# A change to a kernel

A Trainium2 kernel in raw Bass. Each change is traced through the code before it is run; then its result is given, and at the end why.

## The inputs

From the reference program:

~~~python
D_MODEL = 1024
BATCH = 1
SEQ = 128
DEPTH = 2
DEC_BATCH = 1
DEC_SEQ = 512
PAST_LEN = 128
GRID_W = 64
N_MIXERS = 2
N_MLA_LAYERS = (DEPTH + 1) // 2
N_NAT_LAYERS = DEPTH // 2
MLA_HEADS = 16
MLA_NOPE_DIM = 64
MLA_ROPE_DIM = 32
MLA_V_DIM = 64
MLA_Q_LORA = 384
MLA_KV_LORA = 256
MLA_IN_DIM = MLA_Q_LORA + MLA_KV_LORA + MLA_ROPE_DIM
MLA_SCALE = (MLA_NOPE_DIM + MLA_ROPE_DIM) ** -0.5
ROPE_THETA = 10000.0
NAT_HEADS = 16
NAT_HEAD_DIM = D_MODEL // NAT_HEADS
NAT_SCALE = NAT_HEAD_DIM ** -0.5
WIN_H = 8
WIN_W = 16
Q_COLS = WIN_W
K_COLS = 2 * WIN_W
N_COL_BLOCKS = GRID_W // Q_COLS
N_EXPERTS = 16
N_GROUPS = 4
EXPERTS_PER_GROUP = N_EXPERTS // N_GROUPS
TOPK_GROUPS = 1
TOP_K = 2
D_EXPERT = 256
Q_BLOCK = 128
NORM_EPS = 1e-6
NEG_INF = -1e30
kernel_name = 'hybrid_mla_natten_grouped_moe_diffusion_step'
~~~

The reference program's inputs, by name, type and shape:

~~~text
x_prompt: float32 [1, 128, 1024]
x_sample: float32 [1, 512, 1024]
cache_mla_ckv: float32 [1, 1, 128, 256]
cache_mla_krope: float32 [1, 1, 128, 32]
cache_nat_k: float32 [1, 1, 128, 16, 64]
cache_nat_v: float32 [1, 1, 128, 16, 64]
c: float32 [1, 1024]
c_ctx: float32 [1024]
w_ada: float32 [2, 1024, 6144]
b_ada: float32 [2, 6144]
norm_mix: float32 [2, 1024]
norm_ffn: float32 [2, 1024]
norm_final: float32 [1024]
mla_w_in: float32 [1, 1024, 672]
mla_q_norm: float32 [1, 384]
mla_w_uq: float32 [1, 384, 1536]
mla_kv_norm: float32 [1, 256]
mla_w_ukv: float32 [1, 256, 2048]
mla_w_o: float32 [1, 1024, 1024]
nat_w_qkv: float32 [1, 1024, 3072]
nat_rpb: float32 [1, 16, 15, 31]
nat_w_o: float32 [1, 1024, 1024]
w_router: float32 [1024, 16]
router_bias: float32 [16]
moe_w_gate: float32 [2, 16, 1024, 256]
moe_w_up: float32 [2, 16, 1024, 256]
moe_w_down: float32 [2, 16, 256, 1024]
~~~

## The kernel

This version passes the check below. Parts that the changes do not touch are left out, as marked.

~~~python
from contextlib import ExitStack
import numpy as np
import concourse.bass as bass
from concourse import mybir
F32 = mybir.dt.float32
I32 = mybir.dt.int32
U32 = mybir.dt.uint32
ALU = mybir.AluOpType
ACT = mybir.ActivationFunctionType
AXX = mybir.AxisListType.X
P = 128
D = 1024
KD = D // P
# ... lines 14 to 17 left out
GRID_W, ROWS = 64, 8
# ... lines 19 to 21 left out
QL, KVL = 384, 256
# ... lines 23 to 28 left out
LOCAL = 256
# ... lines 30 to 33 left out
TLEN = TOEP * 8
# ... lines 35 to 58 left out
def constants():
# ... lines 60 to 65 left out
    for n, (q0, k0) in enumerate(((0, 0), (48, 32))):
# ... lines 67 to 98 left out
def build(nc, a, o):
    with ExitStack() as ctx:
# ... lines 101 to 105 left out
        X = sb("resid", NT * D)
        W = sb("weights", 3 * 4096)
        HT = sb("ht", KD * TOK)
        R = sb("rows", 6 * D)
# ... lines 110 to 123 left out
        PS = ctx.enter_context(nc.psum_tensor("PS", [P, 8 * 512], F32))
# ... lines 125 to 128 left out
        def x_(t):
            return X[:, t * D:(t + 1) * D]
        def row(i):
            return R[:, i * D:(i + 1) * D]
        def w_place(slot, n):
            return R[:, 0:n] if slot == 3 else X[:, 0:n] if slot == 4 else W[:, slot * 4096:slot * 4096 + n]
        def w_(slot, k, n):
            return w_place(slot, k * n).rearrange("p (k n) -> p k n", k=k)
# ... lines 137 to 141 left out
        def bank(b, n=512, at=0):
# ... lines 143 to 145 left out
        HB = [big(7296 + i * D, D) for i in range(NT)]
        HM = [big(5120 + i * D, D) for i in range(NT)]
# ... lines 148 to 173 left out
        gatT = big(12416, D, KD)
# ... lines 175 to 177 left out
        yb = [big(13568 + i * D, D) for i in range(2)]
        grow = big(512, D)
# ... lines 180 to 194 left out
        zero = big(3400, D)
# ... lines 196 to 205 left out
        gfin = HT[:, 4096:4096 + D]
        at_token = big(2304, NT * P)
        def part_at(l, t):
            at = (0, 2, 4, 6, (6, 0)[l])[t] * 512
            return PS[:, at:at + D]
        modD = nc.dram_tensor("modrows", [DEPTH, 2, 6 * D], F32).ap()
        toepD = nc.dram_tensor("toeplitz", [H, 2 * ROWS, TLEN], F32).ap()
        hD, xD = ([nc.dram_tensor(f"{n}rows{l}", [TOK + 2 * P, D], F32).ap() for l in range(DEPTH)] for n in "hx")
        s_const, s_x, s_vec, s_par, s_ck = (sem(n) for n in ("const_in", "x_in", "vec_in", "gains_and_router_in", "mlacache_in"))
# ... lines 215 to 219 left out
        n_sd, n_rs, n_ha, n_hd, n_tr, n_ta, n_td = (sem(f"norm_{n}") for n in (
# ... lines 221 to 229 left out
        def turned(norm, halves):
            return {"m0": 0, "f0": NT, "m1": 3 * NT, "f1": 4 * NT}[norm] + halves
        def plain(norm, tiles):
            return ("m0", "m1", "fin").index(norm) * NT + tiles
        def hrow(norm, tiles):
            return STORED.index(norm) * NT + tiles
        x_rdy = sem("x_ready")
        r_ab = sem("rows_in")
        r_g = sem("gates_in")
        m_acc = sem("ada_sums_on_dve")
        m_mm, m_b, m_cp, m_st, m_tr, m_md = (sem(f"ada_{n}") for n in ("products", "bias_in", "rows", "stored", "transposed", "columns"))
        w_in = [sem(f"w_in{i}") for i in range(5)]
        w_half = sem("w_in3_second_half")
        g_mm, g_ea, g_ed = (sem(f"products_{x}") for x in ("done", "taken_act", "taken_dve"))
        AT_MM = {"win": 0, "uq": 10, "wo0": 42, "vproj": 52, "wo1": 62}
        AT_EA = {"win": 0, "uq": 5, "vproj": 21}
        AT_ED = {"win": 0, "uq": 5, "wo0": 21, "vproj": 31, "wo1": 32}
        l_sd, l_rs, l_n, l_tr, l_ta, l_td, l_rope, l_qr, k_rc = (sem(n) for n in (
            "lat_sqrt", "lat_rstd", "lat_normed", "lat_transposed", "lat_T_act", "lat_T_dve",
            "k_rope_ready", "q_rope_ready", "krope_copied"))
        a_s, a_mx, a_ex, a_ri, a_pt, a_pa, a_pd, a_pv, a_o, a_rc = (sem(f"att_{n}") for n in (
            "scores", "max", "exp", "rinv", "pT", "pT_act", "pT_dve", "pv", "oT", "rinv_column"))
        k_mm, k_ea, k_ed, q_mm, q_ea = (sem(n) for n in ("kT_done", "kT_act", "kT_dve", "qT_done", "qT_act"))
        ORDER = (CTX, 0, 1, 2, 3)
        NW = H // 2 * NT
        QK = tuple(range(8, 16)) + tuple(range(8))
        ADA_QK = (2, 4, 6, 9, 11)
# ... lines 257 to 267 stand in the diff
        b_ok = sem("bias_masked")
        qk_mm, qk_ea = sem("qkT_done"), sem("qkT_act")
        kc_in, kc_tr, kc_ta = sem("natcache_in"), sem("kc_ko_transposed"), sem("kcT_kout_act")
        ko_out = sem("kout_stored")
        vs_in = sem("v_shifted")
        rr_lt, rr_lc, rr_lg, rr_sg, rr_m, rr_cnt, rr_tot, rr_tab, rr_hot, rr_info = (sem(n) for n in (
            "logitsT_parts", "logitsT_copied", "logits", "scores", "choice", "ranks", "shift_logits_and_choices_summed", "tile_table", "first_slots", "first_info"))
        rr_ls = sem("logits_scaled")
        u_in = [sem(f"expert_gateup_in{i}") for i in range(5)]
        d_in = [sem(f"expert_down_in{i}") for i in range(4)]
        DNS = (4, 4, 3, 3)
        e_gw, e_dw, e_gi, e_ys = ([[sem(f"moe{l}_{n}{i}") for i in range(2)] for l in range(DEPTH)] for n in (
            "gateup_in", "down_in", "rows_in", "y_stored"))
        e_tab, e_next = ([sem(f"moe{l}_{n}") for l in range(DEPTH)] for n in ("tables_ready", "last_tiles_moved"))
        c_in = [sem(f"x_back{t}") for t in range(NT)]
        e_sel = sem("last_slots_in_token_order")
        c_part, c_sum = sem("last_rows_in_token_order"), sem("x_summed")
        (e_tr, e_ta, e_td, e_gu, e_sg, e_ga, e_ac, e_at, e_ae, e_dn, e_gr, e_yd) = (
            [sem(f"moe{l}_{n}") for l in range(DEPTH)] for n in (
                "rowsT", "rowsT_act", "rowsT_dve", "gateup", "sigmoid", "silu", "acts", "actsT", "actsT_sbuf",
                "down", "gate_rows", "y_rows"))
        s_out = sem("outputs")
        e_gate = sem("gather_may_start")
        FRONT = (0, 2, 1, 3)
        LOADS = [[("ada", 0, FRONT[0]), ("ada", 0, FRONT[1]), ("win", 0, 0), ("ada", 0, FRONT[2]), ("win", 0, 1), ("ada", 0, FRONT[3]), ("uq", 0, 0), ("uq", 0, 1), ("ukv", 0, 0)]
                 + [("ada", 0, j) for j in range(4, 12)] + [("wo0", 0, 0), ("wo0", 0, 1)] + [("ada", 1, j) for j in range(4)],
                 [("ada", 1, 4), ("qkv", 0, 4), ("qkv", 0, 5), ("ada", 1, 5), ("ada", 1, 6), ("qkv", 0, 2), ("qkv", 0, 3), ("ada", 1, 7), ("ada", 1, 8),
# ... lines 295 to 315 left out
        def w_slot(what, l=0, j=0):
            g = 0 if (what, l, j) in LOADS[0] else 1
            n = LOADS[g].index((what, l, j))
            return SLOTS_[g][n], w_rank(g, n)
        def products_done(what, l, j):
            if what == "ada" and l and j > 4:
                return m_acc, 16 * (j - 4)
            if what == "ada":
                return m_mm, l * 12 + (FRONT.index(j) if l * 12 + j < 4 else j) + 1
# ... lines 325 to 331 left out
        def last_in(slot, g, n):
            every = [(i, x) for y in range(2) for i, x in zip(SLOTS_[y], LOADS[y])]
            return [x for i, x in every[:n + g * len(SLOTS_[0])] if i == slot][-1]
        def w_wait(eng, what, l=0, j=0):
            slot, r = w_slot(what, l, j)
            eng.wait_ge(w_in[slot], 16 * (r + 1))
            return slot
        def mla_blocks(w, par):
            n = blocks_of(0, w) + par
            dst = PTm[w % 2][:, par * 640:par * 640 + n * P].rearrange("p (c r n) -> p c r n", r=2, n=64)
            src = PS[:, (4 + 2 * par) * 512:(6 + 2 * par) * 512].rearrange("p (r c n) -> p c r n", r=2, n=64)
            return dst, src[:, 0:n]
        def nat_blocks(w, r):
            n = 2 * blocks_of(1, w) + 1
            dst = PTn[w % 2][:, 0:n * P].rearrange("p (c r n) -> p c r n", r=2, n=64)[:, :, r]
            return dst, bank(4 + r, n * 64).rearrange("p (c n) -> p c n", n=64)
        def rinv_row(l, w):
            n = blocks_of(l, w)
            return PTm[w % 2][:, 640 + n * P:768 + n * P] if l == 0 else PTn[w % 2][:, n * P:(n + 1) * P]
        def rinv_spread(l, w):
            at = 108 + 2 * (w % 2)
            dst = spread_rinv[l][:, w % 2 * P:(w % 2 + 1) * P].rearrange("p (x n) -> p x n", x=2)
            return dst, st[:, at:at + 2].unsqueeze(2).to_broadcast([P, 2, 64])
        def out_bank(t, j):
            return 0 if (t, j) == (0, 0) else 4 + j
        def qk_bank(n):
            return (2, 0)[n % 2] if n < 14 else (4, 6)[n % 2]
        def parts_done(l, t):
            return NT * l + t + 1 + l
        def pv_at(l, w):
            return PS[:, PV:PV + P] if l == 0 else bank(6 + w % 2, P)
        block = ctx.enter_context(nc.Block())
        @block.sync
        def _(sp):
            sp.dma_start(vecs[0:16, :], a["cond"]).then_inc(s_vec, 16)
            sp.dma_start(const[:, 0:384], a["const"][:, 0:384]).then_inc(s_const, 16)
            def static_load(g, n):
                src = source(*LOADS[g][n])
# ... lines 370 to 391 stand in the diff
            def bias_in_head(h):
                for v in range(3):
                    off = (h * 2 + (v == 1)) * ROWS * TLEN + (TOEP - 32 - TSTART[v]) * ROWS
                    src = bass.AP(toepD.tensor, off, [[ROWS, 16], [TLEN, ROWS], [1, LOCAL]])
                    sp.dma_start(biasb[h % 4][:, v, P:], src).then_inc(b_in[h % 4], 16)
            for l in range(DEPTH):
                def load_gu(n):
                    b = n % 5
                    sp.dma_start(GU[b], a["gu"][l][EXPERT[n]]).then_inc(u_in[b], 16)
                def load_dn(n):
                    b = n % 4
                    sp.dma_start(DN[b], a["down"][l][EXPERT[n]]).then_inc(d_in[b], 16)
                def static_done(slot):
                    return products_done(*last_in(slot, l, len(LOADS[l])))
                if l == 1:
                    for h in range(4, H, 2):
                        sp.wait_ge(a_mx, 2 * NW + 10 * (h // 2 - 1))
                        bias_in_head(h)
                        bias_in_head(h + 1)
                    sp.wait_ge(a_o, 2 * NW)
                    sp.wait_ge(r_g, 96 + 64)
                    sp.wait_ge(r_ab, 80 * 2)
                    load_gu(0)
                    load_gu(1)
                    load_gu(3)
                sp.wait_ge(*static_done(2))
# ... lines 418 to 458 left out
                if l == 0:
                    sp.wait_ge(c_in[2], 16)
                    for n in range(2, len(LOADS[1])):
# ... lines 462 to 471 left out
        def _(pool):
# ... lines 473 to 477 left out
            def spread(dst, l, cond, m, sm):
                pool.dma_start(dst, bass.AP(modD.tensor, ((l * 2 + cond) * 48 + m) * P, [[0, P], [1, D]])).then_inc(sm, 16)
# ... lines 480 to 506 left out
            for v, (d0, d1) in enumerate(((0, 31), (7, 23))):
# ... lines 508 to 516 left out
            pool.wait_ge(g_mm, AT_MM["win"] + 1)
# ... lines 518 to 524 left out
            pool.wait_ge(g_ea, AT_EA["win"] + 5)
            pool.wait_ge(g_ed, AT_ED["win"] + 5)
            pool.dma_start(o["krope"], lat[:, CTX, QL + KVL:IN_DIM]).then_inc(s_out, 16)
            def rotate(src, dst, t, nh):
# ... lines 529 to 531 left out
                x1, x2 = src[:, :, :, 0, :], src[:, :, :, 1, :]
# ... lines 533 to 548 left out
            pool.wait_ge(g_ea, AT_EA["uq"] + 10)
# ... lines 550 to 562 left out
            def attention_1():
# ... lines 564 to 569 left out
                def bias_masks(h):
                    pool.wait_ge(b_in[h % 4], 48 * (h // 4 + 1) + 16)
                    for n, v in enumerate((0, 2)):
# ... lines 573 to 581 left out
                for j in range(2):
                    pool.wait_ge(g_ea, AT_EA["vproj"] + 9)
# ... lines 584 to 592 left out
            for l in range(DEPTH):
# ... lines 594 to 629 left out
                if l == 1:
                    pool.wait_ge(rr_lg, NT * 2)
                    pool.dma_start(gfin, bass.AP(a["gfin"].tensor, 0, [[0, P], [1, D]])).then_inc(r_ab, 16)
# ... lines 633 to 648 left out
                    pool.nop().then_inc(e_gate, 1)
                    pool.wait_ge(e_tr[l], i * 2 + (STAT + 2))
                    pool.nop().then_inc(e_gate, 1)
                    rows_of(last_token(4), 0)
                    for j in range(2):
                        pool.wait_ge(e_yd[l], i * 2 + (STAT + j))
                        pool.wait_ge(e_ys[l][1 - j], landed + (0, 16)[j])
                        pool.nop().then_inc(e_gate, 1)
                        add_rows(last_token(j), j)
        @block.tensor
        def _(pe):
            def transpose(dst, src, n=P):
                return pe.transpose(dst, src, const[0:n, C_ID:C_ID + n])
            def transpose_halves(dst, src, at):
                for r in range(2):
                    rows = slice(64 * r, 64 * r + 64)
                    ins = pe.transpose(dst[:, at + 512 * r:at + 512 * r + 64], src[rows], const[rows, C_ID + 64 * r:C_ID + 64 * r + 64])
                return ins
            def ada(l, j):
                i = l * 12 + (FRONT.index(j) if l * 12 + j < 4 else j)
                if i >= 2:
                    pe.wait_ge(m_cp, i if i <= 16 else i - 1)
                if i == 3:
                    pe.wait_ge(m_md, col_rank(i))
                if 13 <= i < 16:
                    pe.wait_ge(m_md, col_rank(i))
# ... lines 675 to 682 stand in the diff
                ins.then_inc(m_mm, 1)
            def ada_summed(j):
                i = 12 + j
                pe.wait_ge(m_cp, i - 1)
                pe.wait_ge(m_acc, 16 * (i - 16))
                for c in range(2):
                    pick = const[:, C_PICK + c:C_PICK + c + 2]
                    for g in range(4):
                        ins = pe.matmul(PS[32 * g:32 * g + 2, ada_out_at(i):ada_out_at(i) + P], pick,
                                        acc[c][:, g * P:(g + 1) * P], start=(c == 0), stop=(c == 1))
                ins.then_inc(m_mm, 1)
            def mod_transpose(i):
                pe.wait_ge(m_cp, i + 1)
                if col_rank(i) >= 2:
                    pe.wait_ge(m_md, col_rank(i) - 1)
                transpose(PS[:, mod_at(i):mod_at(i) + P], modrow[:, :]).then_inc(m_tr, 1)
            def x_transposes(s, t):
                pe.wait_ge(n_ha, plain(s, t + 1))
                if t >= 2:
                    pe.wait_ge(n_ta, hcol(s, t - 1))
                    pe.wait_ge(n_td, hcol(s, t - 1))
                b = 2 * (t % 2)
                for c in range(KD):
                    ins = transpose(bank(b, P, c * P), HM[t][:, c * P:(c + 1) * P])
                ins.then_inc(n_tr, 1)
            def first_transposes(t, ks=range(KD)):
# ... lines 709 to 716 stand in the diff
                if KD - 1 in ks:
                    ins.then_inc(n_tr, 1)
            def row_transposes(l, t, j):
                s = f"f{l}"
                pe.wait_ge(x_rdy, 2 * hrow(s, t) + j + 1)
                if t:
                    pe.wait_ge(n_td if j else n_ta, hcol(s, t))
                for c in range(4 * j, 4 * j + 4):
                    ins = transpose(bank(0, P, c * P), x_(t)[:, c * P:(c + 1) * P])
                ins.then_inc(n_tr, 1)
            def logit_parts(l, t):
                s = f"f{l}"
                pe.wait_ge(n_ta, hcol(s, t + 1))
                pe.wait_ge(n_td, hcol(s, t + 1))
                if t == 0:
                    pe.wait_ge(rr_tot, 2 * l + 1)
                    pe.wait_ge(rr_m, (NT + 1) * l + 1)
                at = 3 * 512 + t % 2 * P
                for k in range(2):
                    for g in range(4):
                        n = 2 * g + k
                        ins = pe.matmul(PS[32 * g:32 * g + E, at:at + P], wrf[:, t // CTX, n], hT[:, n, t * P:(t + 1) * P],
                                        start=(k == 0), stop=(k == 1))
                ins.then_inc(rr_lt, 1)
            def logits(l, t):
                pe.wait_ge(rr_lc, NT * l + t + 1)
# ... lines 743 to 774 left out
                        if t == 0:
                            pe.wait_ge(g_ed, AT_ED[f"wo{l}"] + 2 * NT - 1 + b)
                        for c in range(4):
                            k = 4 * b + c
                            ins = pe.matmul(bank(4 + b, P, c * P), HB[t][:, k * P:(k + 1) * P], hot[0][:, t, :],
                                            start=(t == 0 and c == 0), stop=(t == NT - 1 and c == 3))
                return ins
            def first_tokens(l):
                pe.wait_ge(rr_hot, 7 * l + 6)
                for t in range(NT):
                    ins = pe.matmul(bank(6, 1), hot[1][:, t, :], pay2[:, t:t + 1], start=(t == 0), stop=(t == NT - 1))
                ins.then_inc(rr_cnt, 1)
            def gemm_unit(name, u, n, ks, lhs, rhs, done=None):
                if name == "vproj" and u >= 4:
                    pe.wait_ge(g_ea, AT_EA[name] + u - 2)
                elif u >= 2:
                    if u % 2 == 0:
                        pe.wait_ge(g_ea, AT_EA[name] + u // 2)
                    else:
                        pe.wait_ge(g_ed, AT_ED[name] + u // 2)
                for k in range(ks):
                    ins = pe.matmul(bank(4 + u % 2, n), lhs(k), rhs(k), start=(k == 0), stop=(k == ks - 1))
                ins.then_inc(g_mm, 1)
            def lat_transposes(n):
                t = (0, 1, 2, 3, None, 4)[n]
                if t is None:
                    pe.wait_ge(s_ck, 32)
# ... lines 802 to 808 stand in the diff
                    pe.wait_ge(l_td, n - 1)
                b = 2 * (n % 2)
                if t is not None:
                    for c in range(3):
                        transpose(bank(b, P, c * P), lat[:, t, c * P:(c + 1) * P])
                for c in range(2):
                    src = lat[:, t, QL + c * P:QL + (c + 1) * P] if t is not None else ckc[:, c * P:(c + 1) * P]
                    ins = transpose(bank(b + 1, P, c * P), src)
                ins.then_inc(l_tr, 1)
            pe.wait_ge(s_const, 16)
            pe.wait_ge(s_vec, 16)
            pe.transpose(bank(5, 16), vecs[0:16, :], const[0:16, C_ID:C_ID + 16]).then_inc(s_vt, 1)
            pe.wait_ge(s_cond, 1)
# ... lines 822 to 834 stand in the diff
                if 0 in ks:
                    pe.wait_ge(n_ta, 2 * t + 1)
                    pe.wait_ge(n_td, 2 * t + 1)
                if KD // 2 in ks:
                    pe.wait_ge(n_ta, 2 * NT + (1, 1, 2, 2, 3)[t])
                    pe.wait_ge(n_td, 2 * NT + (1, 1, 2, 2, 3)[t])
                for k in ks:
                    ins = pe.matmul(bank(win_bank(u), 336), hT[:, k, t * P:(t + 1) * P], win[j][:, k, :], start=(k == 0), stop=(k == KD - 1))
# ... lines 843 to 852 stand in the diff
            w_wait(pe, "win", 0, 1)
            win_steps(2, lower)
            mod_transpose(2)
            ada(0, FRONT[3])
# ... lines 857 to 862 stand in the diff
            pe.wait_ge(g_ea, AT_EA["win"] + 1)
            pe.wait_ge(g_ed, AT_ED["win"] + 1)
            win_steps(7, range(KD))
            lat_transposes(1)
            win_steps(8, range(KD))
            lat_transposes(2)
            pe.wait_ge(g_ea, AT_EA["win"] + 4)
            win_steps(9, range(KD))
            lat_transposes(3)
            for j in range(2):
                w = w_(w_wait(pe, "uq", 0, j), 3, 768)
                for n in range(2):
                    for t in range(NT):
                        u = (j * 2 + n) * NT + t
                        if u == 0:
                            pe.wait_ge(g_ea, AT_EA["win"] + 5)
                            pe.wait_ge(g_ed, AT_ED["win"] + 5)
                        if u <= 4:
                            pe.wait_ge(l_ta, t + 1)
                        gemm_unit("uq", u, 384, 3, lambda k: cqT[:, k, t * P:(t + 1) * P], lambda k: w[:, k, n * 384:(n + 1) * 384])
                        if u == 1:
                            lat_transposes(4)
                        if u == 2:
                            lat_transposes(5)
                        if u == 13:
                            pe.wait_ge(l_rope, 1)
                            pe.wait_ge(l_ta, 5)
# ... lines 890 to 915 left out
            def mla_between(w):
                p, i = divmod(w, NT)
                if w == 0:
                    pe.wait_ge(g_ea, AT_EA["uq"] + 16)
# ... lines 920 to 986 left out
            def out_step(l, t, j, k):
                slot = w_wait(pe, f"wo{l}", 0, j) if (t, k) == (0, 0) else w_slot(f"wo{l}", 0, j)[0]
                if j == 0 and t < CTX and k == KD - 1:
                    pe.wait_ge(a_o, NW * (l + 1) - 3 + t)
                return pe.matmul(bank(out_bank(t, j)), OT[:, k, t * P:(t + 1) * P], w_(slot, KD, 512)[:, k, :], start=(k == 0), stop=(k == KD - 1))
# ... lines 992 to 1010 left out
            def out_projection(l):
# ... lines 1012 to 1016 left out
                for t in range(NT):
                    for j in range(2):
# ... lines 1019 to 1033 left out
                        if j == 0 and t:
                            if l == 0:
                                mod_transpose(11 + t)
# ... lines 1037 to 1138 left out
            for u, (t, j) in enumerate(WIN):
                if u == 2:
                    wv.append(w_(w_wait(pe, "qkv", 0, 5), KD, 512))
                pe.wait_ge(n_ta, hcol("m1", t + 1))
                pe.wait_ge(n_td, hcol("m1", t + 1))
# ... lines 1144 to 1157 left out
            def nat_scores(w):
# ... lines 1159 to 1165 left out
                half = [slice(64 * par, 64 * par + 64) for par in range(2)]
                if t < CTX:
                    for par in range(2):
                        pe.matmul(bank(at + par, LOCAL), qT[half[par], p, t * P:(t + 1) * P], kT[half[par], p, KEY0[t]:KEY0[t] + LOCAL],
                                  start=True, stop=True)
                for par in range(2):
                    lhs = qT[half[par], p, t * P:(t + 1) * P]
                    if t < CTX:
                        ins = pe.matmul(bank(at + par, P, LOCAL), lhs, kcT[half[par], p, :], start=True, stop=True)
                    else:
                        ins = pe.matmul(bank(at + par, P), lhs, kT[half[par], p, 512:640], start=True, stop=True)
                    ins.then_inc(a_s, 1)
            for n, u in enumerate(QK):
# ... lines 1179 to 1184 left out
                if n == 14:
                    pe.wait_ge(kc_ta, 2)
                    pe.wait_ge(g_ea, AT_EA["vproj"] + 9)
# ... lines 1188 to 1220 left out
            def nat_pv(w):
# ... lines 1222 to 1229 left out
                for c, v in enumerate(vals):
# ... lines 1231 to 1258 left out
            for n in range(2):
                ins = pe.matmul(part_at(1, 4)[:, n * 512:(n + 1) * 512], ident, x_(4)[:, n * 512:(n + 1) * 512], start=False, stop=True)
            ins.then_inc(c_part, 1)
        @block.scalar
        def _(act):
# ... lines 1264 to 1268 left out
            def rms(s, t):
                i = NORMS.index(s)
                ss, sd = (st[:, n + 5 * i:n + 5 * i + 5] for n in (0, 25))
                src = part_at(1, t) if s == "fin" and t == NT - 1 else x_(t)
                link(act.activation((HM if s == "m1" else HB)[t], src, ACT.Square, accum_out=ss[:, t:t + 1]))
                act.activation(sd[:, t:t + 1], ss[:, t:t + 1], ACT.Sqrt, scale=1.0 / D, bias=const[:, C_EPS:C_EPS + 1]).then_inc(n_sd, 1)
            def warm(func):
                act.activation(st[:, 140:141], const[:, C_EPS:C_EPS + 1], func)
            def f_stage(l):
# ... lines 1278 to 1281 left out
                def columns(t):
                    act.wait_ge(n_tr, turned(s, 2 * t + 1))
                    act.activation(hT[:, 0:4, t * P:(t + 1) * P], bank(0).rearrange("p (c n) -> p c n", c=4), ACT.Copy).then_inc(n_ta, 1)
# ... lines 1285 to 1292 left out
                for t in range(NT):
# ... lines 1294 to 1296 left out
                        parts(t - 1)
                        scores(t - 1)
                        warm(ACT.Sqrt)
                    if t == NT - 1:
                        columns(t)
                    act.wait_ge(x_rdy, 2 * hrow(s, t + 1))
                    act.dma_start(xD[l][t * P:(t + 1) * P, :], x_(t)).then_inc(n_st, 16)
                    rms(s, t)
                    warm(ACT.Sigmoid)
                scores(NT - 1)
                store(NT - 1)
            def norm_fin():
                for t in range(NT + 2):
                    if t < NT:
                        if t < NT - 1:
                            act.wait_ge(c_sum, NT + t + 1)
                        else:
                            act.wait_ge(c_part, parts_done(1, t))
                        rms("fin", t)
                    if t >= 2:
                        v = t - 2
                        for cols in ((slice(0, 512), slice(512, D)) if v == NT - 1 else (slice(0, D),)):
                            act.wait_ge(n_ha, plain("fin", v + 1) + (cols.start > 0))
                            act.dma_start(o["y"][v * P:(v + 1) * P, cols], HB[v][:, cols]).then_inc(n_st, 16)
                act.wait_ge(n_st, stored("fin"))
            act.wait_ge(s_vc, 1)
            act.activation(st[:, 144:160], vecT[:, 0:16], ACT.Sigmoid).then_inc(s_sg, 1)
# ... lines 1324 to 1330 stand in the diff
                for k in (0, 1):
                    at = x_place(t, k)
                    ins = act.activation(hT[:, k, t * P:(t + 1) * P], PS[:, at:at + P], ACT.Identity,
                                         scale=mod[:, 1, t // CTX, k:k + 1], bias=mod[:, 0, t // CTX, k:k + 1])
                ins.then_inc(n_ta, 1)
            def x_upper(t):
                act.activation(hT[:, 4:6, t * P:(t + 1) * P], bank(x_bank(t), 2 * P, 2 * P).rearrange("p (c n) -> p c n", c=2), ACT.Copy).then_inc(n_ta, 1)
            x_square(0)
# ... lines 1339 to 1347 stand in the diff
            x_upper(2)
            x_square(4)
            for t in (3, 4):
                x_lower(t)
                x_upper(t)
            act.wait_ge(n_ta, 2 * NT)
            act.wait_ge(m_md, 4)
            for c0, c1 in ((0, 256), (256, 512), (512, 640)):
                c = c0 // 512
                h = hT[:, 4, c0:c1]
                act.activation(h, h, ACT.Identity, scale=mod[:, 1, c, 4:5], bias=mod[:, 0, c, 4:5]).then_inc(n_ta, 1)
            junk = R[:, 5632:5632 + QL]
            def k_half(p, b=4):
                act.wait_ge(k_mm, p + 1)
                act.activation(kTh[2 * p % 4][0:NOPE, :], PS[0:NOPE, b * 512:b * 512 + 768], ACT.Copy).then_inc(k_ea, 1)
            def q_out(h, b=4):
                act.wait_ge(q_mm, h + 1)
                act.activation(qTh[h % 4][0:QD, :], PS[0:QD, b * 512:b * 512 + 640], ACT.Copy).then_inc(q_ea, 1)
            def lat_out(u):
                act.wait_ge(g_mm, AT_MM["win"] + u + 1)
                t, j = WIN[u]
                act.activation(lat[:, t, j * 336:(j + 1) * 336], bank(win_bank(u), 336), ACT.Copy).then_inc(g_ea, 1)
            def lat_rms(t):
                act.wait_ge(g_ea, AT_EA["win"] + (2, 2, 3, 4, 5)[t])
                act.wait_ge(g_ed, AT_ED["win"] + (1, 2, 3, 4, 5)[t])
                at = 80 + 2 * t
                link(act.activation(junk, lat[:, t, 0:QL], ACT.Square, scale=QL ** -0.5, accum_out=st[:, at:at + 1]))
# ... lines 1375 to 1380 left out
            def q_store(u):
                act.wait_ge(g_mm, AT_MM["uq"] + u + 1)
                n, t = divmod(u, NT)
                act.activation(q[:, t, n * 384:(n + 1) * 384], bank(4, 384), ACT.Copy, scale=MLA_SCALE).then_inc(g_ea, 1)
# ... lines 1385 to 1411 left out
            for u in range(0, 12, 2):
# ... lines 1413 to 1418 left out
                act.activation(mv[:, kt, n * 512:(n + 1) * 512], bank(4), ACT.Copy).then_inc(g_ea, 1)
            def exp(l, w, par, dst, src, sign):
# ... lines 1421 to 1425 left out
                act.activation(dst, src, ACT.Exp, scale=sign, bias=st[:, 100 + at:101 + at], accum_out=st[:, 104 + at:105 + at]).then_inc(a_ex, 1)
# ... lines 1427 to 1431 left out
            def pT_out(l, w, dst, src):
# ... lines 1433 to 1436 left out
                act.activation(dst, src, ACT.Copy).then_inc(a_pa, 1)
# ... lines 1438 to 1455 left out
            def moe(l):
# ... lines 1457 to 1478 left out
                if l == 0:
                    act.wait_ge(m_mm, 17)
                for t in range(NT):
                    act.dma_start(x_(t), xD[l][t * P:(t + 1) * P, :]).then_inc(c_in[t], 16)
# ... lines 1483 to 1486 left out
            def v_out(u):
                act.wait_ge(g_mm, AT_MM["vproj"] + u + 1)
                t, j = WIN[u]
                act.activation(nv[:, t, j * 512:(j + 1) * 512], bank(4 + u % 2), ACT.Copy).then_inc(g_ea, 1)
            for t in range(NT + 1):
# ... lines 1492 to 1494 left out
                if t >= 1:
# ... lines 1496 to 1500 left out
                    ins.then_inc(n_ta, 1)
# ... lines 1502 to 1506 left out
            act.activation(kcT[:, :, :], bank(0, D).rearrange("p (c n) -> p c n", c=KD), ACT.Copy).then_inc(kc_ta, 1)
# ... lines 1508 to 1512 left out
            for n in range(15):
# ... lines 1514 to 1516 left out
                if n == 8:
                    act.wait_ge(kc_tr, 2)
                    act.activation(kout, bank(4, D), ACT.Copy).then_inc(kc_ta, 1)
# ... lines 1520 to 1540 left out
        def _(dve):
# ... lines 1542 to 1553 left out
            def norm_fin():
# ... lines 1555 to 1557 left out
                for n in range(2):
                    half = slice(n * 512, (n + 1) * 512)
                    dve.wait_ge(c_part, NT + 1 + n)
                    ins = tt(x_(0)[:, half], x_(0)[:, half], part_at(1, 0)[:, half], ALU.add)
                ins.then_inc(c_sum, 1)
                for t in range(NT):
# ... lines 1564 to 1569 left out
                    src = x_(t) if t < NT - 1 else part_at(1, t)
                    for cols in ((slice(0, D),) if t < NT - 1 else (slice(0, 512), slice(512, D))):
                        dve.scalar_tensor_tensor(out=HB[t][:, cols], in0=src[:, cols], scalar=rs[:, t:t + 1], in1=gfin[:, cols],
                                                 op0=ALU.mult, op1=ALU.mult).then_inc(n_ha, 1)
            def mod_copy(i):
                dve.wait_ge(m_mm, i + 1)
# ... lines 1576 to 1580 left out
            def mod_columns(i):
# ... lines 1582 to 1585 left out
                src = PS[:, mod_at(i):mod_at(i) + P].rearrange("p (g r) -> p r g", r=32)[:, 0:2, :]
                at = 16 + 24 * l
                dst = mod[:, j // 2, :, k0:k0 + 4]
                ins = tt(dst, src, vecT[:, at + 4 * j:at + 4 * j + 4].unsqueeze(1).to_broadcast([P, 2, 4]), ALU.add)
# ... lines 1590 to 1594 left out
            def ada_sums(i):
                w = w_(w_wait(dve, "ada", 1, i - 12), KD, 512)
                dve.wait_ge(m_mm, i)
# ... lines 1598 to 1606 left out
            def ada_rows(i):
                dve.wait_ge(m_mm, i + 1)
                dve.wait_ge(m_b, 32 * (row_rank(i) + 1))
                if i in (4, 16):
                    dve.wait_ge(m_tr, 4 if i == 4 else 8)
                else:
                    dve.wait_ge(m_st, 32 * row_rank(i))
                ins = tt(modrow[:, :], PS[:, ada_out_at(i):ada_out_at(i) + P], adab[:, 0:P], ALU.add)
                if i % 12 in (8, 9):
                    link(ins)
                    ins = dve.scalar_tensor_tensor(out=modrow[:, :], in0=modrow[:, :], scalar=1.0, in1=adab[:, P:2 * P], op0=ALU.add, op1=ALU.mult)
                ins.then_inc(m_cp, 1)
            for b, at in ((6, 0), (7, 0), (7, 384)):
                link(dve.memset(bank(b, P, at), 0.0))
            dve.wait_ge(s_vt, 1)
            dve.tensor_copy(vecT[:, 0:16], bank(5, 16)).then_inc(s_vc, 1)
            dve.wait_ge(s_vc, 1)
            dve.wait_ge(s_sg, 1)
            tt(condT[:, :].rearrange("p (k c) -> p c k", c=2), vecT[:, 0:16].rearrange("p (c k) -> p c k", c=2),
               st[:, 144:160].rearrange("p (c k) -> p c k", c=2), ALU.mult).then_inc(s_cond, 1)
            dve.memset(toep[:, 0], -NEG).then_inc(s_toep, 1)
            def x_scaled(t):
                rstd("m0", t)
                dve.wait_ge(n_rs, t + 1)
                dve.tensor_scalar(HB[t], x_(t), st[:, 50 + t:51 + t], None, ALU.mult).then_inc(n_ha, 1)
            def x_columns(t):
                dve.wait_ge(n_tr, t + 1)
                for k in (2, 3):
                    at = x_place(t, k)
                    ins = dve.tensor_scalar(hT[:, k, t * P:(t + 1) * P], PS[:, at:at + P],
# ... lines 1637 to 1647 stand in the diff
            dve.wait_ge(m_md, 2)
# ... lines 1649 to 1656 stand in the diff
            mod_copy(2)
            mod_columns(2)
            mod_copy(3)
            mod_columns(3)
            dve.wait_ge(m_md, 4)
            dve.wait_ge(n_ta, 2 * NT)
            dve.wait_ge(n_td, 2 * NT)
            for c0, c1 in ((0, 256), (256, 512), (512, 640)):
                for k in (5, 6, 7):
                    c = c0 // 512
                    h = hT[:, k, c0:c1]
                    ins = dve.tensor_scalar(h, h, mod[:, 1, c, k:k + 1], mod[:, 0, c, k:k + 1], ALU.mult, ALU.add)
                ins.then_inc(n_td, 1)
            def k_half(p, b=4):
                dve.wait_ge(k_mm, p + 1)
                dve.tensor_copy(kTh[(2 * p + 1) % 4][0:NOPE, :], PS[NOPE:2 * NOPE, b * 512:b * 512 + 768]).then_inc(k_ed, 1)
            def lat_out(u):
                dve.wait_ge(g_mm, AT_MM["win"] + u + 1)
                t, j = WIN[u]
                dve.tensor_copy(lat[:, t, j * 336:(j + 1) * 336], bank(win_bank(u), 336)).then_inc(g_ed, 1)
            def lat_norm(t):
                at = 90 + 2 * t
                dve.wait_ge(l_sd, t + 1)
                dve.reciprocal(st[:, at:at + 2], st[:, at:at + 2]).then_inc(l_rs, 1)
                dve.wait_ge(l_rs, t + 1)
                if t == 0:
                    dve.wait_ge(s_par, 64)
                dve.wait_ge(g_ea, AT_EA["win"] + (2, 2, 3, 4, 5)[t])
# ... lines 1685 to 1739 left out
            def pT_out(l, w, dst, src):
# ... lines 1741 to 1744 left out
                dve.tensor_copy(dst, src).then_inc(a_pd, 1)
# ... lines 1746 to 1787 left out
            def f_stage(l):
# ... lines 1789 to 1811 left out
                def reduce(dst, src, op):
                    return dve.tensor_reduce(dst, src, AXX, op)
                def x_half(t, j):
# ... lines 1815 to 1818 left out
                    xs = x_(t)[:, j * 512:(j + 1) * 512]
                    tt(xs, xs, tmpw[j], ALU.add).then_inc(x_rdy, 1)
                def h_scaled(t, j):
# ... lines 1822 to 1827 left out
                    return dve.scalar_tensor_tensor(out=HB[t][:, n], in0=x_(t)[:, n], scalar=rs[:, t:t + 1], in1=row(t // CTX)[:, n],
# ... lines 1829 to 1836 left out
                def columns(t):
                    dve.wait_ge(n_tr, turned(s, 2 * t + 2))
                    dve.tensor_copy(hT[:, 4:8, t * P:(t + 1) * P], bank(1).rearrange("p (c n) -> p c n", c=4)).then_inc(n_td, 1)
# ... lines 1840 to 1846 left out
                def choose(t):
# ... lines 1848 to 1870 left out
                    elif t == NT - 1:
# ... lines 1872 to 1987 left out
            def moe(l):
# ... lines 1989 to 2062 left out
                def gate_half(n):
                    half = slice(n * 512, (n + 1) * 512)
                    link(dve.tensor_scalar(grow[:, half], row(4)[:, half], rs_[:, 120:121], None, ALU.mult))
                    link(dve.scalar_tensor_tensor(out=grow[:, half], in0=row(5)[:, half], scalar=rs_[:, 121:122], in1=grow[:, half], op0=ALU.mult, op1=ALU.add))
                def y_half(n):
                    half = slice(n * 512, (n + 1) * 512)
                    dve.wait_ge(e_dn[l], trips * 2 + (STAT + n))
                    tt(yb[0][:, half], bank(1 + n), grow[:, half], ALU.mult).then_inc(e_yd[l], 1)
# ... lines 2071 to 2079 left out
            def x_sum(l, t):
                dve.wait_ge(c_part, parts_done(l, t))
                dve.wait_ge(c_in[t], 16 * (l + 1))
                tt(x_(t), x_(t), part_at(l, t), ALU.add).then_inc(c_sum, 1)
# ... lines 2084 to 2092 left out
            for t in range(NT + 1):
                if t < NT - 1:
                    x_sum(0, t + 1)
                if t < NT:
# ... lines 2097 to 2099 left out
                    dve.tensor_scalar(HM[t], x_(t), st[:, at:at + 1], None, ALU.mult).then_inc(n_ha, 1)
                if t == NT:
                    v_out(1)
                if t >= 1:
# ... lines 2104 to 2108 left out
                    ins.then_inc(n_td, 1)
# ... lines 2110 to 2112 left out
            for w in range(NW + 3):
                if w < NW:
                    p, i = divmod(w, NT)
                    t = ORDER[i]
                    for par in range(2):
# ... lines 2118 to 2123 left out
                        if t < CTX:
                            if w >= 3:
                                dve.wait_ge(a_pt, 2 * NW + 2 * w + par - 5)
                            if i == 1:
                                dve.wait_ge(b_in[h % 4], 48 * (h // 4 + 1) + 16)
# ... lines 2129 to 2144 left out
def kernel(**inputs):
# ... lines 2146 to 2148 left out
    def chunks(w, cols):
        k, n = w.shape
        v = w.reshape(k // P, P, n // cols, cols).transpose(2, 1, 0, 3)
        return np.ascontiguousarray(v).reshape(n // cols, P, -1)
    x = a["x_sample"][0].reshape(ROWS, GRID_W, D).transpose(1, 0, 2).reshape(-1, D)
    gu = np.stack([a["moe_w_gate"], a["moe_w_up"]], 3)
    gu = gu.reshape(DEPTH, E, KD, P, 2 * DE).transpose(0, 1, 3, 2, 4)
    down = a["moe_w_down"].reshape(DEPTH, E, 2, P, D).transpose(0, 1, 3, 2, 4)
# ... lines 2157 to 2160 left out
    arrays = {
# ... lines 2162 to 2166 left out
        "win": chunks(a["mla_w_in"][0], 336),
# ... lines 2168 to 2173 left out
        "down": down.reshape(DEPTH, E, P, 2 * D),
# ... lines 2175 to 2179 left out
        "gfin": a["norm_final"].reshape(1, D),
        "ckv": a["cache_mla_ckv"][0, 0],
        "krope": a["cache_mla_krope"][0, 0],
        "natk": a["cache_nat_k"][0, 0].reshape(P, D),
        "natv": a["cache_nat_v"][0, 0].reshape(P, D),
# ... lines 2185 to 2187 left out
    ins = {n[3:]: nc.dram_tensor(n, v.shape, F32, kind="ExternalInput").ap() for n, v in arrays.items()}
    outs = {n: nc.dram_tensor(f"out_{n}", s, F32, kind="ExternalOutput").ap() for n, s in (
        ("y", (TOK, D)), ("ckv", (P, KVL)), ("krope", (P, ROPE)), ("k", (P, D)), ("v", (P, D)))}
# ... lines 2191 to 2193 left out
    ys = y[:512].reshape(GRID_W, ROWS, D).transpose(1, 0, 2).reshape(1, 512, D)
    return (y[512:].reshape(1, P, D), ys, r["out_ckv"].reshape(1, 1, P, KVL), r["out_krope"].reshape(1, 1, P, ROPE),
            r["out_k"].reshape(1, 1, P, H, 64), r["out_v"].reshape(1, 1, P, H, 64))
~~~

## The check

Each version is built for the chip and then run in the instruction-level simulator with its race detector on. The run must end, and the outputs must be finite and agree with the reference within bounds. A version can fail by a data race, a semaphore race, a deadlock, NaN or inf, wrong values, a read of memory that it has not written, or a refusal by the build. The simulator fills memory that was never written with NaN and refuses most reads of bytes that still belong to an earlier tile.

## Change 1, to the kernel above

~~~diff
--- before.py
+++ after.py
@@ -257,11 +257,11 @@
         WIN = ((0, 0), (1, 0), (0, 1), (1, 1), (2, 0), (2, 1), (3, 0), (3, 1), (4, 0), (4, 1))
         PV = 512 + 256
         def x_bank(t):
-            return 2 if t == 1 else 0
+            return 2 if t in (1, 3) else 0
         def x_place(t, k):
             return (x_bank(t) + k // 2 % 2) * 512 + (k // 4 * 2 + k % 2) * P
         def win_bank(u):
-            return (4, 5, 0, 1, 2, 3, 6, 4, 5, 6)[u]
+            return (4, 5, 0, 1, 6, 3, 2, 4, 5, 6)[u]
         def blocks_of(l, w):
             return 1 if w % NT == 0 else (NT, 3)[l]
         b_in = [sem(f"bias_in{i}") for i in range(4)]
@@ -370,22 +370,34 @@
                 slot = SLOTS_[g][n]
                 if w_rank(g, n):
                     sp.wait_ge(*products_done(*last_in(slot, g, n)))
+                half = src.shape[1] // 2
                 if slot == 3:
-                    half = src.shape[1] // 2
                     sp.dma_start(R[:, 0:half], src[:, 0:half]).then_inc(w_in[slot], 16)
                     sp.dma_start(R[:, half:2 * half], src[:, half:]).then_inc(w_half, 16)
+                elif LOADS[g][n][0] == "win":
+                    sp.dma_start(w_place(slot, half), src[:, 0:half]).then_inc(w_in[slot], 16)
+                elif (g, n) == (0, 1):
+                    sp.dma_start(w_place(slot, half), src[:, 0:half]).then_inc(w_in[slot], 16)
+                    sp.dma_start(w_place(slot, 2 * half)[:, half:], src[:, half:]).then_inc(s_x, 16)
                 else:
                     sp.dma_start(w_place(slot, src.shape[1]), src).then_inc(w_in[slot], 16)
             for n in range(len(LOADS[0])):
                 static_load(0, n)
-                for t in {1: (0, 1), 2: (2, 3, 4)}.get(n, ()):
-                    sp.dma_start(x_(t), a["x"][t * P:(t + 1) * P, :]).then_inc(b_in[t] if t < 4 else s_x, 16)
+                if n < 3:
+                    sp.dma_start(x_(n), a["x"][n * P:(n + 1) * P, :]).then_inc(b_in[n], 16)
+                if n == 2:
+                    sp.dma_start(X[:, 3 * D:5 * D].rearrange("p (t d) -> p t d", t=2),
+                                 a["x"][3 * P:5 * P, :].rearrange("(t p) d -> p t d", t=2)).then_inc(b_in[3], 16)
                 if LOADS[0][n] == ("ada", 1, 0):
                     sp.wait_ge(q_mm, H)
                     sp.dma_start(GU[0], a["gu"][0][EXPERT[0]]).then_inc(u_in[0], 16)
                     sp.wait_ge(a_o, NW)
                     sp.dma_start(GU[1], a["gu"][0][EXPERT[1]]).then_inc(u_in[1], 16)
                 if n == 5:
+                    sp.wait_ge(m_mm, 3)
+                    for j in range(2):
+                        half = KD // 2 * 336
+                        sp.dma_start(w_place(w_slot("win", 0, j)[0], 2 * half)[:, half:], a["win"][j][:, half:]).then_inc(w_half, 16)
                     sp.dma_start(const[:, 384:], a["const"][:, 384:NCONST]).then_inc(s_const, 16)
                     sp.wait_ge(s_toep, 2)
                     sp.dma_start(toepD, toep.rearrange("h v r d a -> h (v r) (d a)")).then_inc(s_toepd, 16)
@@ -675,8 +687,8 @@
                 slot = w_wait(pe, "ada", l, j)
                 w = w_(slot, KD, 512)
                 for k in range(KD):
-                    if slot == 3 and k == KD // 2:
-                        pe.wait_ge(w_half, 16)
+                    if i in (1, 2) and k == KD // 2:
+                        pe.wait_ge(s_x if i == 1 else w_half, 16)
                     for g in range(4):
                         ins = pe.matmul(PS[32 * g:32 * g + 2, ada_out_at(i):ada_out_at(i) + P], condT[:, 2 * k:2 * k + 2],
                                         w[:, k, g * P:(g + 1) * P], start=(k == 0), stop=(k == KD - 1))
@@ -709,8 +721,8 @@
                 if ks[0] == 0:
                     pe.wait_ge(n_ha, t + 1)
                     if t >= 2:
-                        pe.wait_ge(n_ta, (2, 6, 8)[t - 2])
-                        pe.wait_ge(n_td, (2, 6, 8)[t - 2])
+                        pe.wait_ge(n_ta, (2, 4, 6)[t - 2])
+                        pe.wait_ge(n_td, (2, 4, 6)[t - 2])
                 for k in ks:
                     at = x_place(t, k)
                     ins = transpose(PS[:, at:at + P], HB[t][:, k * P:(k + 1) * P])
@@ -802,7 +814,7 @@
                 else:
                     pe.wait_ge(l_n, 2 * t + 2)
                 if n < 2:
-                    pe.wait_ge(g_ea, AT_EA["win"] + n + 2)
+                    pe.wait_ge(g_ea, AT_EA["win"] + 2 * n + 2)
                     pe.wait_ge(g_ed, AT_ED["win"] + n + 2)
                 if n >= 2:
                     pe.wait_ge(l_ta, min(n - 1, 4))
@@ -822,13 +834,12 @@
             ada(0, FRONT[0])
             pe.wait_ge(s_rows, 80)
             pe.transpose(bank(5, 48, 16), vecb[0:48, :], const[0:48, C_ID:C_ID + 48]).then_inc(s_vt, 1)
+            first_transposes(0)
             mod_transpose(0)
             ada(0, FRONT[1])
+            mod_transpose(1)
+            first_transposes(1)
             lower, upper = range(KD // 2), range(KD // 2, KD)
-            first_transposes(0, lower)
-            mod_transpose(1)
-            first_transposes(0, upper)
-            first_transposes(1)
             win = [w_(w_slot("win", 0, j)[0], KD, 336) for j in range(2)]
             def win_steps(u, ks):
                 t, j = WIN[u]
@@ -843,10 +854,13 @@
                 if KD - 1 in ks:
                     ins.then_inc(g_mm, 1)
             w_wait(pe, "win", 0, 0)
-            for t, u in enumerate((0, 1, 4, 6)):
-                win_steps(u, lower)
-                if t < 3:
-                    first_transposes(t + 2)
+            win_steps(0, lower)
+            win_steps(1, lower)
+            first_transposes(2)
+            first_transposes(3)
+            win_steps(4, lower)
+            first_transposes(4)
+            win_steps(6, lower)
             ada(0, FRONT[2])
             pe.wait_ge(n_ta, 2 * NT)
             pe.wait_ge(n_td, 2 * NT)
@@ -857,6 +871,7 @@
             win_steps(3, lower)
             mod_transpose(3)
             win_steps(5, lower)
+            pe.wait_ge(w_half, 48)
             for u in range(7):
                 win_steps(u, upper)
             lat_transposes(0)
@@ -1324,7 +1339,7 @@
             act.wait_ge(s_const, 16)
             warm(ACT.Sqrt)
             def x_square(t):
-                act.wait_ge(b_in[t] if t < 4 else s_x, 16)
+                act.wait_ge(b_in[min(t, 3)], 16)
                 rms("m0", t)
             def x_lower(t):
                 act.wait_ge(n_tr, t + 1)
@@ -1339,9 +1354,9 @@
             x_square(1)
             act.wait_ge(m_md, 2)
             x_lower(0)
-            x_square(2)
             x_upper(0)
             x_lower(1)
+            x_square(2)
             x_upper(1)
             x_square(3)
             x_lower(2)
@@ -1637,11 +1652,11 @@
                                             mod[:, 1, t // CTX, k:k + 1], mod[:, 0, t // CTX, k:k + 1], ALU.mult, ALU.add)
                 ins.then_inc(n_td, 1)
                 dve.tensor_copy(hT[:, 6:8, t * P:(t + 1) * P], bank(x_bank(t) + 1, 2 * P, 2 * P).rearrange("p (c n) -> p c n", c=2)).then_inc(n_td, 1)
+            x_scaled(0)
             mod_copy(0)
             dve.wait_ge(s_vt, 2)
             link(dve.tensor_copy(vecT[:, 16:64], bank(5, 48, 16)))
             mod_columns(0)
-            x_scaled(0)
             mod_copy(1)
             x_scaled(1)
             mod_columns(1)
@@ -1649,8 +1664,8 @@
             x_columns(0)
             x_columns(1)
             x_scaled(2)
+            x_scaled(3)
             x_columns(2)
-            x_scaled(3)
             x_columns(3)
             x_scaled(4)
             x_columns(4)
~~~

### Trace

1. The diff, hunk by hunk.
- `x_bank` puts tile 3 in PSUM banks 2/3. `win_bank` swaps u=4 (2→6) and u=6 (6→2).
- The sync loads: ada n=1 is split over `w_in` and `s_x`, win loads bring only a first half, and the second halves go on `w_half` after `m_mm` 3. x tiles 3 and 4 come in one DMA on `b_in[3]`.
- `ada`: the second-half wait is now chosen by i (1: `s_x`, 2: `w_half`).
- `first_transposes`: thresholds (2,6,8) become (2,4,6).
- `lat_transposes`: the `g_ea` threshold becomes 2n+2.
- PE order: transposes and win steps are reordered, and `pe.wait_ge(w_half, 48)` is added.
- ACT: `x_square(4)` waits on `b_in[3]`, and `x_square(2)` moves two calls later.
- DVE: `x_scaled(0)` comes before `mod_copy(0)`, and `x_scaled(3)` before `x_columns(2)`.

2. Win halves. `chunks(a["mla_w_in"][0], 336)` gives rows of 8*336 = 2688 elements, so `half` is 1344. `KD // 2 * 336` is also 1344, and the late DMA fills [1344, 2688). The lower steps use k=0..3, which is elements 0..1343, inside the first half. The upper steps k=4..7 follow `pe.wait_ge(w_half, 48)`. Sources of `w_half` are slot 3's second half (16) and two win halves (32), so 48 means all three landed, provided slot 3 is loaded once up to here. `SLOTS_` is left out, but the earlier fixed wait of 16 fits that.

3. Can a win half satisfy the wait of 16 in `ada` i=2? The win halves are issued after `sp.wait_ge(m_mm, 3)`. The third `m_mm` increment is on the last matmul of i=2, which follows that very wait. So the increments are ordered after it. Two DMAs sharing the semaphore do no harm, because only their full total is awaited.

4. Does `sp.wait_ge(m_mm, 3)` deadlock? Sync has by then issued loads n=0..5 and all x tiles. PE reaches the end of i=2 needing the win first half of n=2, ada n=0, 1, 3 and x. The second const part and `toepD` come later, and no printed line before i=2 on PE, ACT or DVE needs them. No cycle appears in the printed lines.

5. `s_x` and `b_in`. `s_x` receives 16 from the upper half of ada n=1 only, and PE waits on it at i=1, k=4. `b_in[0..3]` receive 16 each, so the later `48 * (h // 4 + 1) + 16` still counts correctly. `b_in[min(t, 3)]` for t=4 waits for the joint DMA. The view `X[:, 3 * D:5 * D]` is [128, 2, 1024], and the source rows 384..639 are rearranged to the same shape. The partition is dim 0 on the SBUF side.

6. DVE and ACT order at the front. `x_scaled(0)` needs `x_square(0)`, which needs `b_in[0]` and the constants. PE then does `first_transposes(0)`, `mod_transpose(0)` (m_cp 1), `ada` i=1, `mod_transpose(1)` (m_cp 2) and `first_transposes(1)` (n_ha 2). DVE's order is scaled 0, copy 0, columns 0, copy 1, scaled 1, columns 1. Each step's producer precedes it, and `m_md` 2 then frees ACT. `x_scaled(3)` needs `x_square(3)`, which ACT runs before `x_lower(2)`. PE reaches tile 2's transposes without needing n_ha 4. No cycle.

7. Transposes into the x banks. Tiles 0, 2, 4 use banks 0/1, and tiles 1, 3 use banks 2/3. ACT adds two to `n_ta` per tile (lower, upper) in tile order, and DVE does the same on `n_td`. Tile 2 replaces tile 0, so 2 and 2 are needed; tile 3 replaces tile 1, so 4 and 4; tile 4 replaces tile 2, so 6 and 6. The tuple (2, 4, 6) gives exactly that.

8. Win step u=4 in bank 6. That bank was zeroed as an ada or modulation area. By then n_ta 5 is required, which follows ACT's `m_md` 2, hence the DVE reads for i=0 and 1. The earlier version also occupied bank 6 before `ada` i=2, with u=6. For u=9, also bank 6, `pe.wait_ge(g_ea, AT_EA["win"] + 4)` covers the evacuation of u=4, if ACT takes even u as the `lat_rms` thresholds indicate.

9. Win step u=6 in bank 2. Is tile 3's transposed data fully read when these matmuls start? The PE order is `win_steps(4, lower)`, `first_transposes(4)`, `win_steps(6, lower)`. `WIN[6]` is (3, 0), so t=3. The waits are `pe.wait_ge(n_ta, 2 * t + 1)` and `pe.wait_ge(n_td, 2 * t + 1)`, both 7. With `ks` = 0..3 the `KD // 2 in ks` branch does not run.
ACT's seventh increment is `x_lower(3)`; the eighth is `x_upper(3)`. The latter reads `bank(x_bank(t), 2 * P, 2 * P)`, which with the new `x_bank(3)` = 2 is bank 2, columns 256..511, where k=4 and 5 were put. The win matmul writes `bank(win_bank(u), 336)` = bank 2, columns 0..335. Columns 256..335 overlap, on all 128 partitions.

10. Does another line order `x_upper(3)` before u=6? `first_transposes(4)` waits n_ta 6, n_td 6 and n_ha 5. The last comes from DVE's `x_scaled(4)`, which needs ACT's `x_square(4)`. ACT issues `x_upper(2)`, `x_square(4)`, then `x_lower(3)`, `x_upper(3)`, so `x_square(4)` is before the read, not after it. DVE's `x_columns(3)` is before `x_scaled(4)`, but it reads k=2, 3, 6, 7 in bank 3 and is not ACT's work anyway. The full `pe.wait_ge(n_ta, 2 * NT)` comes only after u=6 and `ada` i=2.
So PE's release at n_ta 7 comes exactly as ACT begins the read of bank 2. Nothing orders the two. The Trainium skill's PSUM page says a TensorE write and a ScalarE read of one bank and quadrant at once is a collision even on disjoint columns, and here the columns overlap too. With `start=True` at k=0 the write replaces tile 3's k=4 values, so hT could also go wrong.

11. Old placement as a check on the count: u=6 sat in bank 6, and u=4 in bank 2 followed tile 3's transposes with n_ta 6 awaited, while bank 2 held only tile 1 (needs 4). The wait of 2t+1 was enough there; the swap moved u=6 onto its own tile's bank.

12. `lat_transposes`: n=0 needs banks 0 and 1 (u=2, u=3): ea 2, ed 2. n=1 needs banks 2 and 3 (u=6, u=5): ea 4, ed 3. The new formula gives 2, 4. ACT's order of taking u=6 before the turned copies of n=1 is in left-out lines and stays open.

13. Weighing. The halves, semaphores and transposes close. The unordered pair of step 9, PE's `win_steps(6, lower)` into bank 2 against ACT's `x_upper(3)` out of it, exists on every schedule and is met early. It should be reported as a data race before values could be compared.

Verdict before the run: it fails with a data race (chance of passing: 4 in 100).

### Result

The version failed with a data race.

~~~text
PsumBankConflict: PSUM bank conflict (core 0): PE WRITE(PS) and the earlier Activation READ(PS) both use PSUM bank 2, partitions 0-31, and nothing orders them: the earlier instruction is Activation instruction #24 and engine PE is only synchronized with Activation instructions through #23.
Prior Instruction I-7841 : ACT Activation out=[dt.float32@ht_set+2944:[[5120, 128], [640, 2], [1, 128]]] in=[dt.float32@PS_set+1280:[[4096, 128], [1, 256]], 0, 1, 0] func=ActivationFunctionType.Copy  update:S[norm_hT_act]++1
Current Instruction I-1525 :  PE Matmult wait:S[norm_hT_dve]>=7 out=[dt.float32@PS_set+1024:[[4096, 128], [1, 336]]] in=[dt.float32@weights_set+8192:[[12288, 128], [1, 336]], dt.float32@ht_set+384:[[5120, 128], [1, 128]]] start_tensor_calc=True stop_tensor_calc=False tile_size=(128, 128) tile_position=(0, 0) 
~~~

## Trying a fix

Steps 9 and 10 found this fault: Activation #24 reads `PS_set+1280`, which is `x_upper(3)`, and PE writes `PS_set+1024` for `win_steps(6, lower)`, both in bank 2. PE is ordered only through #23. A wait for `n_ta` 8 before that step is missing; it keeps both placements.

~~~diff
--- before.py
+++ after.py
@@ -861,4 +861,5 @@
             win_steps(4, lower)
             first_transposes(4)
+            pe.wait_ge(n_ta, 8)
             win_steps(6, lower)
             ada(0, FRONT[2])
~~~

`n_ta` 8 is the increment of `x_upper(3)`, the last reader of bank 2; DVE reads tile 3 only from bank 3. ACT gets there on `n_tr` 4, already issued by PE, so no cycle arises. Win steps 2, 3 and 5 follow the wait for `2 * NT`. What stays open rests on left-out lines: the slots, above all a further load counted on `w_half`, and the order in which ACT takes the win results. Chance of passing: 84 in 100.

The patched version passed the check.

The run confirms that the wait for `n_ta` 8 closes the race and that no second fault lay behind it in the simulator; the patched version was not run on a chip. It cures the fault and keeps both bank placements. It gives up the overlap of `win_steps(6, lower)`, and of the PE work queued behind it, with `x_upper(3)`. The passing run tests the hunks together, so none is proven alone.

## Why change 1 failed

The rule is the message's: two engines' accesses to one PSUM bank and quadrant need an order between them. The Trainium skill's PSUM page agrees that a TensorE write and a ScalarE read there at once raise an error. Before the change, the wait for the operands sufficed, because u=6 wrote bank 6 and tile 3 lay in banks 0 and 1. On a chip the error would be raised when the two meet, and the overlap could also corrupt `hT` (not run).

The trace in hindsight. The trace's verdict was right, and so was the forecast of the try. Steps 9 and 10 decided it: the first found the wait one increment short, and the second found no other line that orders the pair. Step 2 rested on the left-out `SLOTS_`, and step 12 on left-out ACT lines for the order in which u=6 is taken. The patched version keeps every hunk of the change and passes, so in the simulator neither doubt is a fault.

To carry over. When a change moves a matmul output onto a PSUM bank that also holds that tile's own transposed data, count which increment marks the last read of the bank, and compare it with the wait that only covers the operands.
